# A change to a kernel

A Trainium2 kernel in Tile. Each change is traced through the code before it is run; then its result is given, and at the end why.

## The inputs

From the reference program:

~~~python
D_MODEL = 1024
BATCH = 1
SEQ = 1024
DEPTH = 1
DEC_BATCH = 8
DEC_SEQ = 16
PAST_LEN = 128
CHUNK = 64
LEFT_CHUNKS = 8
ATTN_REACH = LEFT_CHUNKS * CHUNK
N_HEADS_A = 8
HEAD_DIM_A = 64
D_A = N_HEADS_A * HEAD_DIM_A
REL_CLIP = 128
N_REL = 2 * REL_CLIP + 1
MLP_CHUNK = 128
N_GROUPS_B = 4
D_B = 512
GROUP_DIM_B = D_B // N_GROUPS_B
D_FF = ((8 * D_MODEL // 3 + 255) // 256) * 256
CONV_W = 3
N_BRANCH = 2
D_IN = 3 * D_A + 2 * D_B + N_BRANCH * D_MODEL
EPS = 1e-6
kernel_name = 'streaming_band_attn_spatial_gating_convffn'
_first_inputs = setup_inputs
_narrow_inputs = setup_inputs
~~~

The reference program's inputs, by name, type and shape:

~~~text
x_prompt: float32 [1, 1024, 1024]
x_sample: float32 [8, 16, 1024]
cache_attn_k: float32 [1, 8, 128, 8, 64]
cache_attn_v: float32 [1, 8, 128, 8, 64]
cache_ffn_conv: float32 [1, 8, 2, 2816]
c_prompt: float32 [1, 1024]
c_sample: float32 [8, 1024]
norm1_g: float32 [1, 1024]
norm2_g: float32 [1, 1024]
w_ada: float32 [1, 1024, 6144]
b_ada: float32 [1, 6144]
w_in: float32 [1, 1024, 4608]
q_norm_g: float32 [1, 64]
k_norm_g: float32 [1, 64]
rel_bias: float32 [1, 8, 257]
v_norm_g: float32 [1, 512]
w_spatial: float32 [1, 4, 128, 128]
b_spatial: float32 [1, 4, 128]
w_out_a: float32 [1, 512, 1024]
w_out_b: float32 [1, 512, 1024]
w_out: float32 [1, 1024, 1024]
w_ffn_in: float32 [1, 1024, 5632]
ffn_conv_w: float32 [1, 3, 2816]
ffn_conv_b: float32 [1, 2816]
w_ffn_out: float32 [1, 2816, 1024]
~~~

## The kernel

This version passes the check below. Parts that the changes do not touch are left out, as marked.

~~~python
from contextlib import ExitStack
from itertools import zip_longest
import concourse.bass as bass
import concourse.tile as tile
from concourse import mybir
from concourse._compat import with_exitstack
from concourse.masks import make_identity
F32 = mybir.dt.float32
F32R = mybir.dt.float32r
AF = mybir.ActivationFunctionType
ALU = mybir.AluOpType
AX = mybir.AxisListType
P = 128
D = 1024
KD = D // P
SEQ = 1024
NTP = SEQ // P
NT = NTP + 1
TOK = NT * P
CH = 384
NC = TOK // CH
QB = TOK // 4
DB, DS = 8, 16
H, DH = 8, 64
DA = H * DH
NPAIR = H // 2
NREL = 257
BAND = 640
DFF = 2816
NF = DFF // P
EPS = 1e-6
NEG = -1.0e30
@with_exitstack
def tile_layer(ctx: ExitStack, tc: tile.TileContext, io):
# ... lines 35 to 37 left out
    const = ctx.enter_context(tc.tile_pool(name="const", bufs=1))
    xp = ctx.enter_context(tc.tile_pool(name="xp", bufs=1))
    wp = ctx.enter_context(tc.tile_pool(name="wp", bufs=9))
    wst = ctx.enter_context(tc.tile_pool(name="wst", bufs=5))
    slot = ctx.enter_context(tc.tile_pool(name="slot", bufs=14))
    psums = ctx.enter_context(ExitStack())
    banks = {}
    def psum_phase(mm, tp, s):
        psums.close()
        pl = psums.enter_context(tc.tile_pool(name=f"psum{mm}{tp}{s}", bufs=1, space=bass.MemoryType.PSUM))
        banks.update(pool=pl, mm=mm, tp=tp, s=s)
    psum_phase(3, 3, 1)
    dram = ctx.enter_context(tc.tile_pool(name="dram", bufs=1, space=bass.MemoryType.DRAM))
    def dap(t, off, ap):
        return bass.AP(tensor=t.tensor, offset=t.offset + off, ap=ap)
    def stile(n, name, dt=F32):
        t = slot.tile([P, 1152], dt, tag="s", name=name)
        return t[:, :n]
    def mmps(name, n=512):
        return banks["pool"].tile([P, 512], F32, tag="mm", name=name, bufs=banks["mm"])[:, :n]
    def tpps(name, n=512):
        return banks["pool"].tile([P, 512], F32, tag="tp", name=name, bufs=banks["tp"])[:, :n]
    def sps2(name):
        return banks["pool"].tile([P, 2, 512], F32, tag="s", name=name, bufs=banks["s"])
    def split(hi, lo, src, eng=None):
        act.activation(hi, src, AF.Copy)
        (eng or dve).tensor_tensor(lo, src, hi.bitcast(F32), ALU.subtract)
    def load_w(src, shape, name, eng=None):
        n = 1
        for s in shape:
            n *= s
        st = wst.tile([P, 512], F32, tag="wst", name=f"{name}s")
        dst = st[:, :n]
        if len(shape) == 2:
            dst = dst.rearrange("p (a b) -> p a b", a=shape[0])
        if len(shape) == 3:
            dst = dst.rearrange("p (c a b) -> p c a b", c=shape[0], a=shape[1])
            for i in range(shape[0]):
                sp.dma_start(dst[:, i], src[:, i])
        else:
            sp.dma_start(dst, src)
        w = wp.tile([P, 2, 512], F32R, tag="w", name=name)
        split(w[:, 0, :n], w[:, 1, :n], st[:, :n], eng)
        return w
    def mm3(ps, pairs):
        n = len(pairs)
        for i, (ah, al, bh, bl) in enumerate(pairs):
            pe.matmul(ps, lhsT=ah, rhs=bh, start=(i == 0), stop=False)
            pe.matmul(ps, lhsT=ah, rhs=bl, start=False, stop=False)
            pe.matmul(ps, lhsT=al, rhs=bh, start=False, stop=(i == n - 1))
    def mm_tok(ps, xT, w, t, n):
        c, o = divmod(t * P, CH)
        hi, lo = xT[0][c], xT[1][c]
        mm3(ps, [(hi[:, k, o:o + P], lo[:, k, o:o + P], w[k][:, 0, :n], w[k][:, 1, :n]) for k in range(len(w))])
    def mm_feat(ps, xT, w, o, c):
        hi, lo = xT[0][c], xT[1][c]
        mm3(ps, [(w[k][:, 0, o:o + P], w[k][:, 1, o:o + P], hi[:, k, :], lo[:, k, :]) for k in range(len(w))])
    def new_xT(name):
        return [[xp.tile([P, KD, CH], F32R, tag=f"x{a}{c}", name=f"{name}{a}{c}") for c in range(NC)] for a in range(2)]
    ident = const.tile([P, P], F32, name="ident")
    make_identity(nc, ident)
    mhalf = const.tile([P, 4], F32, name="mhalf")
    pool.memset(mhalf, -0.5)
    def rstd_of(ss, n, width, pl, name):
        r = pl.tile([P, n], F32, tag=f"rs{n}", name=name, bufs=3)
        pool.tensor_scalar(r, ss, 1.0 / width, EPS, ALU.mult, ALU.add)
        pool.tensor_tensor(r, r, mhalf[:, 0:n], ALU.pow)
        return r
    NPAR = 2 * KD + KD + KD + 4 * NF + 1
    parT = const.tile([P, P], F32, name="parT")
    G2 = const.tile([P, KD, 9], F32, name="G2")
    S2 = const.tile([P, KD, 9], F32, name="S2")
    ada_d = dram.tile([3, P, 512], F32, name="ada_d")
    mb_d = dram.tile([KD, P, TOK], F32, name="mb_d")
    ga_d = dram.tile([KD, P, TOK], F32, name="ga_d")
    x1_d = dram.tile([TOK, D], F32, name="x1_d")
    aT_d = [dram.tile([P, TOK], F32, name=f"aT_d{f}") for f in range(NF)]
    rel_d = dram.tile([H, 512], F32, name="rel_d")
    relx_d = dram.tile([H, P, 512], F32, name="relx_d")
    x_p = io["x_prompt"].rearrange("b s d -> (b s) d")
    x_s = io["x_sample"].rearrange("b s d -> (b s) d")
    def xrows(t):
        return x_p[t * P:(t + 1) * P, :] if t < NTP else x_s
    w_in = io["w_in"][0]
    w_ada = io["w_ada"][0]
    cond = ctx_h.enter_context(tc.tile_pool(name="cond", bufs=1))
    cT = cond.tile([P, KD, 32], F32, name="cT")
    bp = ctx_h.enter_context(tc.tile_pool(name="bp", bufs=1))
    G1 = bp.tile([P, KD, 9], F32, name="G1")
    S1 = bp.tile([P, KD, 9], F32, name="S1")
    craw = stile(D, "craw")
    parr = cond.tile([P, P], F32, name="parr")
# ... lines 130 to 132 left out
    def load_x(c):
        buf = xp.tile([P, 3, D], F32, tag=f"x{c}2", name=f"xin{c}") if c < 2 else None
        for t in range(3 * c, 3 * c + 3):
            xts[t] = stile(D, f"x{t}") if buf is None else buf[:, t - 3 * c, :]
            sp.dma_start(xts[t], xrows(t))
            little()
            yield
    small = []
    def little():
        if small:
            sp.dma_start(*small.pop(0))
    def feat_rows(t):
        return t.rearrange("o (f p) -> (o f) p", p=P)
# ... lines 146 to 153 left out
    def load_ada(q):
        for u in (0, 2, 1, 3):
            dst = stile(D, f"adaw0_{q}_{u}").rearrange("p (k n) -> p k n", k=4)
            c0 = (u // 2) * D + q * 256
            r0 = (u % 2) * 512
            sp.dma_start(dst, w_ada[r0:r0 + 512, c0:c0 + 256].rearrange("(k r) n -> r k n", k=4))
            little()
            ada_u[q, u] = dst
            yield
    def both(*gens):
        for _ in zip_longest(*gens):
            pass
    both(load_ada(0), load_x(0))
    def load_block(src, n0, n, name, nk=KD, eng=None):
        return [load_w(src[k * P:(k + 1) * P, n0:n0 + n], [n], f"{name}_{k}", eng) for k in range(nk)]
    def load_pairs(src, n0, name, nk=KD):
        w = []
        for k in range(0, nk, 2):
            t = load_w(src[k * P:(k + 2) * P, n0:n0 + 256].rearrange("(k r) n -> r k n", k=2), [2, 256], f"{name}_{k}")
            w += [t[:, :, 0:256], t[:, :, 256:512]]
        return w
# ... lines 175 to 177 left out
    ps = tpps("cps")
# ... lines 179 to 181 left out
    def normalise(xt, pl, jk, nm):
        ss = pl.tile([P, 1], F32, tag="ss", name=f"{nm}ss", bufs=4)
        act.activation(jk, xt, AF.Square, accum_out=ss)
        r = rstd_of(ss, 1, D, pl, f"{nm}r")
        dve.tensor_scalar(xt, xt, r, None, ALU.mult)
    def transpose_k(c, k, xs, nm):
        ps = tpps(f"{nm}ps{c}_{k}", CH)
        for i in range(3):
            pe.transpose(ps[:, i * P:(i + 1) * P], xs[i][:, k * P:(k + 1) * P], ident)
        return ps
    def modulate(xT, c, k, x, G, S, pl, nm, tag="modt", bufs=3):
        npr = CH if c < NC - 1 else CH - P
        t = pl.tile([P, CH], F32, tag=tag, name=f"{nm}t{c}_{k}", bufs=bufs)
# ... lines 195 to 221 left out
    def ada_T(sb, g):
        pst = tpps(f"adat{g}")
        for b in range(4):
            pe.transpose(pst[:, b * P:(b + 1) * P], sb[:, b * P:(b + 1) * P], ident)
        return pst.rearrange("p (b j r) -> p j b r", b=4, j=4)
    def bc9(v):
        return v.unsqueeze(2).to_broadcast([P, KD, 9])
    h1T = new_xT("h1T")
    wv = []
    NE = 5
    vbps = [mmps(f"vbps{t}") for t in range(3)]
    jps = sps2("jps").rearrange("p a b -> p (a b)")
    def mm_tok_k(ps, xT, w, t, k, n):
        c, o = divmod(t * P, CH)
        ah, al = xT[0][c][:, k, o:o + P], xT[1][c][:, k, o:o + P]
        pe.matmul(ps, lhsT=ah, rhs=w[:, 0, :n], start=(k == 0), stop=False)
        pe.matmul(ps, lhsT=ah, rhs=w[:, 1, :n], start=False, stop=False)
        pe.matmul(ps, lhsT=al, rhs=w[:, 0, :n], start=False, stop=(k == KD - 1))
    def vb_early(q, c):
        for k in (2 * q, 2 * q + 1):
            for t in range(3 * c, min(3 * c + 3, NE)):
                mm_tok_k(vbps[t], h1T, wv[k], t, k, 512)
    def load_wv(q):
        for k in (2 * q, 2 * q + 1):
            wv.append(load_w(w_in[k * P:(k + 1) * P, 2048:2560], [512], f"wv_{k}", pool))
    def ada_mm(q):
        ps = tpps(f"adaps0_{q}", P)
        for k in range(KD):
            for j in range(4):
                pe.matmul(ps[32 * j:32 * j + 32, :], lhsT=cT[:, k, :], rhs=ada_u[q, 2 * (j // 2) + k // 4][:, k % 4, (j % 2) * P:(j % 2 + 1) * P], start=(k == 0), stop=(k == KD - 1))
        return ps
    def shift_scale(q, ps):
        sb = bp.tile([P, P], F32, tag="adasb", name=f"adasb0_{q}", bufs=2)
        dve.tensor_copy(sb, ps)
        pst = tpps(f"adat0_{q}", P)
        pe.transpose(pst, sb, ident)
        pv = pst.rearrange("p (j r) -> p j r", j=4)
        qs = slice(2 * q, 2 * q + 2)
        def per_feature(v):
            return v[:, qs].unsqueeze(2).to_broadcast([P, 2, 9])
        dve.tensor_tensor(G1[:, qs, :], pv[:, 2:4, 0:9], per_feature(adab[:, KD:]), ALU.add)
        dve.tensor_tensor(G1[:, qs, :], G1[:, qs, :], per_feature(n1g), ALU.mult)
        dve.tensor_tensor(S1[:, qs, :], pv[:, 0:2, 0:9], per_feature(adab[:, 0:KD]), ALU.add)
    def modulate_q(c, q):
        for k in (2 * q, 2 * q + 1):
            modulate(h1T, c, k, xk[c][k], G1, S1, bp, "h1")
    xk = []
    ps0 = ada_mm(0)
    ps = tpps("parps")
# ... lines 271 to 278 left out
    qgc = const.tile([P, 1], F32, name="qgc")
# ... lines 280 to 334 left out
    if True:
        vg = bp.tile([P, 512], F32, name="vg")
        sp.dma_start(vg, dap(io["v_norm_g"], 0, [[0, P], [1, 512]]))
        bsp = bp.tile([P, 4, P], F32, name="bsp")
# ... lines 339 to 341 left out
        wsT = bp.tile([P, 4, P], F32, name="wsT")
        ps = tpps("wsps")
# ... lines 344 to 347 left out
        wss = bp.tile([P, 4, P], F32, name="wss")
# ... lines 349 to 352 left out
        def mix_tile(t, vn):
            ws = wsT if t < NTP else wss
            mp = tpps(f"mixps{t}")
            for g in range(4):
                pe.matmul(mp[:, g * P:(g + 1) * P], lhsT=vn[:, g * P:(g + 1) * P], rhs=ws[:, g, :], start=True, stop=True)
            for g in range(4):
                md, ms, bs = mix[g][:, t * P:(t + 1) * P], mp[:, g * P:(g + 1) * P], bsp[:, g, :]
                if t == NTP:
                    md, ms = md.rearrange("p (b s) -> p b s", b=DB), ms.rearrange("p (b s) -> p b s", b=DB)
                    bs = bsp[:, g, 0:DS].unsqueeze(1).to_broadcast([P, DB, DS])
                dve.tensor_tensor(md, ms, bs, ALU.add)
# ... lines 364 to 371 left out
        for t in range(NT):
# ... lines 373 to 377 left out
            gv = bp.tile([P, 512], F32, tag="gv", name=f"gv{t}", bufs=2)
            act.activation(gv, ps, AF.Gelu_apprx_tanh)
            vn = bp.tile([P, 512], F32, tag="vn", name=f"vn{t}", bufs=2)
            ss = bp.tile([P, 1], F32, tag="ss", name=f"vss{t}", bufs=4)
# ... lines 382 to 391 left out
        for g in range(4):
# ... lines 393 to 395 left out
            for c in range(NC):
# ... lines 397 to 399 left out
                u = bp.tile([P, 512], F32, tag="gv", name=f"u{g}_{c}", bufs=2)[:, :CH]
# ... lines 401 to 435 left out
        for _ in ada_steps:
# ... lines 437 to 439 left out
    with tc.tile_pool(name="atp", bufs=1) as atp:
        kg = atp.tile([P, DH], F32, name="kg")
# ... lines 442 to 447 left out
        def out_rows(new, cached, t, c0, n):
            if t < NTP:
                return io[new].rearrange("o b s h d -> (o b s) (h d)")[(t - 4) * P:(t - 3) * P, c0:c0 + n]
            return io[cached].rearrange("o b s h d -> (o b s) (h d)")[:, c0:c0 + n]
# ... lines 452 to 469 left out
        def project_qk(p):
# ... lines 471 to 495 left out
            for t in range(NT):
                ps = mmps(f"qkps{p}_{t}", 2 * P)
                mm_tok(ps, h1T, w, t, 2 * P)
                qk = atp.tile([P, 2 * P], F32, tag="qk", name=f"qk{p}_{t}", bufs=3)
                act.activation(qk, ps, AF.Square)
                ss = atp.tile([P, 4], F32, tag="ss4", name=f"ss{p}_{t}", bufs=3)
# ... lines 502 to 515 left out
        def softmax_rows(s, ssum, m):
            dve.tensor_scalar(m, m, -1.0, None, ALU.mult)
            act.activation(s, s, AF.Exp, bias=m, accum_out=ssum)
            dve.reciprocal(ssum, ssum)
            dve.tensor_scalar(s, s, ssum, None, ALU.mult)
        def load_bias(p):
            bias = []
            for e in range(2):
                h = 2 * p + e
                b = atp.tile([P, BAND], F32, tag="bias", name=f"bias{h}", bufs=2)
                for i in range(2):
                    sp.dma_start(b[:, 192 * i:192 * (i + 1)], dap(rel_d, h * 512, [[0, P], [1, 192]]))
                sp.dma_start(b[:, 384:640], dap(relx_d, h * P * 512 + 254, [[511, P], [1, 256]]))
                pool.memset(b[0:64, 576:640], NEG)
                pool.memset(b[64:128, 0:64], NEG)
                bias.append(b)
            return bias
        def halves(e):
            return slice(64 * e, 64 * e + 64), slice(64 - 64 * e, 128 - 64 * e)
        qls = [atp.tile([P, 2, P], F32R, name=f"ql{i}") for i in range(2)]
        for ql in qls:
            pool.memset(ql.bitcast(F32), 0.0)
        def queries(p, t):
            qd = atp.tile([P, 2, P], F32R, tag="qd", name=f"qd{p}_{t}", bufs=2)
            ql = qls[t % 2]
            q = qf[:, t * P:(t + 1) * P]
            asked.add((p, t))
            act.activation(qd, q.unsqueeze(1).to_broadcast([P, 2, P]), AF.Copy)
            for e in range(2):
                hs, os_ = halves(e)
                pool.tensor_tensor(ql[hs, e, :], q[hs], qd[hs, e, :].bitcast(F32), ALU.subtract)
                dve.tensor_copy(qd[os_, e, :], q[hs])
            return qd, ql
        def attend(p, t, e, out):
# ... lines 550 to 556 left out
            L = min(BAND, (t + 1) * P)
# ... lines 558 to 568 left out
            s = atp.tile([P, BAND], F32, tag="sc", name=f"sc{p}_{t}_{e}", bufs=2)
            st = atp.tile([P, 4], F32, tag="st", name=f"st{p}_{t}_{e}", bufs=5)
# ... lines 571 to 573 left out
            pT = atp.tile([P, BAND], F32, tag="pT", name=f"pT{p}_{t}_{e}", bufs=3)
# ... lines 575 to 590 left out
        def sample_setup():
            qs = stile(DB * NPAIR * 32 + P, "qbd")
            bc, bn = qs[:, DB * NPAIR * 32:], atp.tile([P, DS], F32, name="bn")
# ... lines 594 to 603 left out
        def sample(b):
# ... lines 605 to 621 left out
            s = atp.tile([P, BAND], F32, tag="sc", name=f"ssc{b}", bufs=2)
            st = atp.tile([P, 4], F32, tag="st", name=f"sst{b}", bufs=5)
# ... lines 624 to 632 left out
            pT = atp.tile([P, BAND], F32, tag="pT", name=f"spT{b}", bufs=3)
# ... lines 634 to 640 left out
            ob = atp.tile([P, P], F32, tag="qk", name=f"sob{b}", bufs=3)
# ... lines 642 to 649 left out
        def gate_a(blk):
            wg = load_pairs(w_in, 2560 + 256 * blk, f"wga{blk}")
            for i in range(2):
                for c in range(NC):
                    ps = mmps(f"gaps{blk}_{i}_{c}", CH)
                    mm_feat(ps, h1T, wg, i * P, c)
                    g = wst.tile([P, 512], F32, tag="wst", name=f"ga{blk}_{i}_{c}")[:, :CH]
                    act.activation(g, ps, AF.Copy)
                    sp.dma_start(ga_d[2 * blk + i, :, c * CH:(c + 1) * CH], g)
                    yield
        for _ in project_v(0):
# ... lines 661 to 666 left out
        for _ in range(NT):
# ... lines 668 to 670 left out
        def rest(p):
            return [(qks[p], 0.3)] * 2
        def qk(p, n=NT):
            return [(qks[p], 2.7)] * n
        def gate(n):
            return [(gates, 3.9)] * n
# ... lines 677 to 681 left out
        live = []
        def step():
            for g in list(live):
                if next(g, live) is live:
                    live.remove(g)
# ... lines 687 to 706 left out
        while live:
            step()
    def gate_rows(g, j, gp, gs):
        base = (g * P + 32 * j) * 512
        sp.dma_start(gp, dap(ada_d, base, [[0, P], [1, 512]]))
        for b in range(DB):
            sp.dma_start(gs[DS * b:DS * (b + 1), :], dap(ada_d, base + (1 + b) * 512, [[0, DS], [1, 512]]))
# ... lines 714 to 728 left out
    with tc.tile_pool(name="mp", bufs=1) as mp_:
        for j in range(KD):
# ... lines 731 to 737 left out
            for c in range(NC):
# ... lines 739 to 741 left out
                m = mp_.tile([P, CH], F32, tag="m", name=f"m{j}_{c}", bufs=3)
# ... lines 743 to 745 left out
    NV = 306
    def staged(name, n=512):
        return wst.tile([P, 512], F32, tag="wst", name=name)[:, :n]
    class Operands:
        def __init__(self, u):
            self.u, self.g, self.r = u, {}, {}
        def raws(self, names):
            for n in names:
                self.r[n] = stile(4 * QB, f"raw{n}{self.u}").rearrange("p (k n) -> p k n", k=4)
        def slots(self, names):
            for n in names:
                self.g[n] = [stile(4 * QB, f"op{n}{self.u}", F32R).rearrange("p (k n) -> p k n", k=4)]
        def chunks(self, c, names):
            ts = [xp.tile([P, 10, QB], F32R, tag=f"x{a}{c}", name=f"op{self.u}{a}{c}") for a in range(2)]
            for i, n in enumerate(names[:4]):
                self.g[n] = [ts[i // 2][:, 4 * (i % 2):4 * (i % 2) + 4, :]]
            self.g[names[4]] = [t[:, 8:10, :] for t in ts]
        def at(self, op, k):
            r = []
            for part in "hl":
                g = self.g[op + part]
                r.append(g[0][:, k, :] if len(g) == 1 else g[k // 2][:, k % 2, :])
            return r
        def sum(self, dst, x, y, op, a=0, b=QB):
            dve.tensor_tensor(*(self.r[n][:, :, a:b] for n in (dst, x, y)), op)
        def split(self, op, src):
            h, l, r = self.g[op + "h"], self.g[op + "l"], [self.r[src]]
            n = max(len(h), len(l))
            for i in range(n):
                hh, ll, rr = (g[i] if len(g) == n else g[0][:, 2 * i:2 * i + 2, :] for g in (h, l, r))
                act.activation(hh, rr, AF.Copy)
                dve.tensor_tensor(ll, rr, hh.bitcast(F32), ALU.subtract)
        def modulated(self, name, k, x, o, on_act=True):
            t = self.r[name][:, k % 4, o:o + x.shape[-1]]
            if on_act:
                act.activation(t, x, AF.Identity, bias=S2[:, k, 0:1], scale=G2[:, k, 0:1])
            else:
                dve.tensor_scalar(t, x, G2[:, k, 0:1], S2[:, k, 0:1], ALU.mult, ALU.add)
        def modulated_samples(self, name, h, x, o):
            t = self.r[name][:, :, o:o + P].rearrange("p k (b s) -> p k b s", b=DB)
            ks = slice(4 * h, 4 * h + 4)
            for v, src, op in ((G2, x.rearrange("p (k b s) -> p k b s", k=4, b=DB), ALU.mult), (S2, t, ALU.add)):
                dve.tensor_tensor(t, src, v[:, ks, 1:9].unsqueeze(3).to_broadcast([P, 4, DB, DS]), op)
    def x1_T(ts, k, nm):
        ps = tpps(f"h2ps{nm}_{k}", P * len(ts))
        for i, t in enumerate(ts):
            pe.transpose(ps[:, i * P:(i + 1) * P], x1[t][:, k * P:(k + 1) * P], ident)
        return ps
    opnd = [Operands(0), Operands(1)]
    RAWS = ["11", "12", "21", "22"]
    SUMS = {"S1": ("S1", "21", "22", ALU.add), "S3": ("21", "11", "21", ALU.subtract), "S2": ("11", "S1", "11", ALU.subtract), "S4": ("12", "12", "11", ALU.subtract)}
    HOME = {"A11": "11", "A12": "12", "A22": "22", "S1": "S1", "S3": "21", "S2": "11", "S4": "12"}
    def sums(o, names, a=0, b=QB):
        for n in names:
            o.sum(*SUMS[n], a, b)
    def low_slot(o, n):
        o.slots([n + "l"])
        o.split(n, HOME[n])
    def transposed(tag, t, h):
        ps = tpps(f"h2ps{tag}_{h}")
        for i in range(4):
            pe.transpose(ps[:, i * P:(i + 1) * P], x1[t][:, (4 * h + i) * P:(4 * h + i + 1) * P], ident)
        return ps
    def between():
        o = opnd[0]
        yield 2, True, 0.65, 0.0
        o.raws(RAWS[:2])
        for k in range(KD):
            o.modulated(RAWS[k // 4], k, x1_T((0, 1, 2), k, "0")[:, 0:QB], 0)
            yield 2, True, 0.65, 0.0
        o.raws(RAWS[2:])
        o.chunks(0, ("A11h", "A11l", "A12h", "A12l", "A22h"))
        o.split("A11", "11")
        yield 2, True, 1.3, 1.4
        o.split("A12", "12")
        yield 4, True, 0.65, 0.0
        for k in range(KD):
            o.modulated(RAWS[2 + k // 4], k, x1_T((2, 3, 4), k, "1")[:, 32:32 + QB], 0)
            yield 4, True, 0.65, 0.0
        o.raws(["S1"])
        for n in ("S1", "S3", "S2", "S4"):
            sums(o, (n,))
            yield 4, True, 0.0, 1.4
        for n in ("S2", "S1"):
            o.slots((n + "h", n + "l"))
            o.split(n, HOME[n])
            yield 4, True, 1.3, 1.4
        yield 5, False, 1.3, 1.4
        o.chunks(1, ("S3h", "S3l", "A22l", "S4h", "S4l"))
        for n in ("S3", "A22", "S4"):
            o.split(n, HOME[n])
            yield 5, False, 1.3, 1.4
        o = opnd[1]
        o.raws(RAWS)
        yield 6, True, 0.95, 0.0
        for k in range(KD):
            ps = x1_T((4, 5, 6), k, "2")
            o.modulated(RAWS[k // 4], k, ps[:, 64:64 + QB], 0)
            o.modulated(RAWS[2 + k // 4], k, ps[:, 64 + QB:], 0)
            yield 6, True, 0.95, 0.0
        for n in ("A11", "A12"):
            o.slots((n + "h", n + "l"))
            o.split(n, HOME[n])
            yield 6, True, 1.3, 1.4
        o.raws(["S1"])
        yield 8, True, 0.0, 1.4
        for h in range(2):
            o.modulated_samples(RAWS[2 + h], h, transposed("S", NTP, h), QB - P)
            yield 8, True, 0.0, 1.4
        sums(o, ("S1", "S3"), QB - P, QB)
        yield 8, True, 0.0, 1.4
        sums(o, ("S2", "S4"), QB - P, QB)
        yield 8, True, 0.0, 1.4
    def last_tile():
        o = opnd[1]
        for h in range(2):
            ps = transposed("L", last, h)
            for i in range(4):
                o.modulated(RAWS[2 + h], 4 * h + i, ps[:, i * P:(i + 1) * P], 32, i % 2 == 0)
        yield
        sums(o, ("S1", "S3", "S2", "S4"), 0, QB - P)
        o.chunks(2, ("A22h", "A22l", "S1h", "S3h", "S2h"))
        low_slot(o, "S2")
        yield
        low_slot(o, "S1")
        yield
        low_slot(o, "S3")
        yield
        o.split("A22", "22")
        yield
        o.slots(["S4h"])
        low_slot(o, "S4")
        yield
    g1pool = ExitStack()
    ow = g1pool.enter_context(tc.tile_pool(name="ow", bufs=1))
    g1p, g1s, junk2 = (ow.tile([P, D], F32, name=n) for n in ("g1p", "g1s", "junk2"))
    for j in range(2):
        gate_rows(1, j, g1p[:, 512 * j:512 * (j + 1)], g1s[:, 512 * j:512 * (j + 1)])
    x1 = [stile(D, f"x1_{t}") for t in range(NT)]
    w_o = io["w_out"][0]
    wfi = io["w_ffn_in"][0].rearrange("(h k p) (a n) -> h p k a n", h=2, p=P, a=2)
    def up_weights(f, W):
        raw = {}
        for h in range(2):
            for a in range(2):
                t = staged(f"b{f}_{h}{a}")
                sp.dma_start(t.rearrange("p (k n) -> p k n", k=4), wfi[h, :, :, a, f * P:(f + 1) * P])
                raw[h, a] = t
        b11, b12, b21, b22 = raw[0, 0], raw[0, 1], raw[1, 0], raw[1, 1]
        def put(name, src):
            w = wp.tile([P, 2, 512], F32R, tag="w", name=f"w{name}_{f}")
            split(w[:, 0, :], w[:, 1, :], src)
            W[name] = w
        put("B11", b11)
        yield
        put("B21", b21)
        t3 = staged(f"t3_{f}")
        pool.tensor_tensor(t3, b22, b12, ALU.subtract)
        pool.tensor_tensor(b12, b12, b11, ALU.subtract)
        t1 = b12
        yield
        t2 = staged(f"t2_{f}")
        pool.tensor_tensor(t2, b22, t1, ALU.subtract)
        put("T2", t2)
        yield
        put("T1", t1)
        pool.tensor_tensor(b21, b21, t2, ALU.subtract)
        yield
        put("T3", t3)
        yield
        put("T4", b21)
        yield
        put("B22", b22)
        yield
    W = [{} for _ in range(NF)]
    ws = [up_weights(f, W[f]) for f in range(NF)]
    last = NTP - 1
    by_hand = ctx.enter_context(ExitStack())
    by_hand.enter_context(tc.manual_schedule(engines={pe.engine, act.engine, dve.engine}))
    passes = [(0, range(5)), (1, range(NT)), (0, (5, 6, 8, 7))]
    def wo_tiles(blk, i, wo):
        for k in range(KD):
            wo.append(load_w(w_o[k * P:(k + 1) * P, 512 * blk:512 * (blk + 1)], [512], f"wo{i}_{k}"))
            yield
    scaled_at = {}
    later = []
    step_n, halves_done = 0, [0] * NT
    credit = {"act": 0.0, "dve": 0.0}
    fill = between()
    item = next(fill)
    def spend(a, d):
        credit["act"] -= a
        credit["dve"] -= d
    def fill_in(e):
        while e is not None and min(credit.values()) > 0:
            t, scaled, a, d = e
            if not ((scaled_at.get(t, 1 << 20) <= step_n) if scaled else halves_done[t] == 2):
                break
            spend(a, d)
            e = next(fill, None)
        return e
    def scale_tile(t, ss):
        r = rstd_of(ss, 1, D, ow, f"x1n{t}r")
        later.append((step_n + 3, lambda: dve.tensor_scalar(x1[t], x1[t], r, None, ALU.mult)))
        scaled_at[t] = step_n + 5
    def square_tile(t):
        ss = ow.tile([P, 1], F32, tag="ss", name=f"x1n{t}ss", bufs=4)
        act.activation(junk2, x1[t], AF.Square, accum_out=ss)
        later.append((step_n + 1, lambda: scale_tile(t, ss)))
    def do_later():
        for e in [e for e in later if e[0] <= step_n]:
            later.remove(e)
            e[1]()
    wos = [[] for _ in passes]
    loads = [wo_tiles(blk, i, wos[i]) for i, (blk, _) in enumerate(passes)] + [ws[0]]
    for _ in loads[0]:
        pass
    for i, (blk, tiles) in enumerate(passes):
        for t in tiles:
            bs = slice(512 * blk, 512 * (blk + 1))
            xr = ow.tile([P, 512], F32, tag="xr", name=f"xr{blk}_{t}", bufs=4)
            sp.dma_start(xr, xrows(t)[:, bs])
# ... lines 968 to 970 left out
            for k in range(KD):
                w = wos[i][k]
                for n, (a, b) in enumerate(((hi, 0), (hi, 1), (lo, 0))):
                    pe.matmul(ps, lhsT=a[:, k, o:o + P], rhs=w[:, b, :], start=(k == n == 0), stop=(k == KD - 1 and n == 2))
                step_n += 1
                for e in credit:
                    credit[e] = min(credit[e] + 0.72, 2.0)
                if t == tiles[-1] and next(loads[i + 1], loads) is not loads:
                    spend(0.63, 0.69)
                do_later()
                item = fill_in(item)
            gt = g1p if t < NTP else g1s
            dve.tensor_tensor(x1[t][:, bs], ps, gt[:, bs], ALU.mult)
            (pool if i < 2 else dve).tensor_tensor(x1[t][:, bs], x1[t][:, bs], xr, ALU.add)
            spend(0.0, 0.7 if i < 2 else 1.4)
            halves_done[t] += 1
            if halves_done[t] == 2:
                spend(1.25, 0.75)
                sp.dma_start(x1_d[t * P:(t + 1) * P, :], x1[t])
                later.append((step_n + 2, lambda t=t: square_tile(t)))
    for _ in fill:
        pass
    while later:
        step_n += 1
        do_later()
    for _ in ws[0]:
        pass
    g1pool.close()
    fp = ctx.enter_context(tc.tile_pool(name="fp", bufs=1))
    glast = fp.tile([P, 512], F32, name="glast")
    ccT = fp.tile([P, 3, P], F32, name="ccT")
    def vtile(name, n=QB):
        return fp.tile([P, NV], F32, tag="v", name=name, bufs=16)[:, :n]
# ... lines 1004 to 1007 left out
    for i in range(3):
        n = min(P, 2 * DB * NF - i * P)
        sp.dma_start(ccr[0:n, i, :], ccsrc[i * P:i * P + n, :])
    ps = tpps("ccps")
    for i in range(3):
        pe.transpose(ps[:, i * P:(i + 1) * P], ccr[:, i, :], ident)
    dve.tensor_copy(ccT, ps[:, 0:3 * P].rearrange("p (a b) -> p a b", a=3))
    ccv = ccT.rearrange("p a b -> p (a b)")[:, 0:2 * DB * NF].rearrange("p (b j f) -> p f b j", b=DB, j=2)
    pool.memset(glast[:, 18 * NF:], 0.0)
    glv = glast[:, 0:18 * NF].rearrange("p (r f) -> p f r", f=NF)
    def product(ps, u, op, w, begin):
        n = 0
        for k in range(4):
            hi, lo = opnd[u].at(op, k)
            ks = slice(k * P, (k + 1) * P)
            for wj, x in ((0, hi), (0, lo), (1, hi)):
                pe.matmul(ps, lhsT=w[:, wj, ks], rhs=x, start=(begin and n == 0), stop=(n == 11), skip_group_check=True)
                n += 1
    halo = [None]
    def gate_rows_in(f, c, fill):
        gp = vtile(f"gp{f}_{c}", NV)
        if c == 0:
            pool.memset(gp[:, 0:2], 0.0)
        else:
            pool.tensor_copy(gp[:, 0:2], halo[0][:, QB:QB + 2])
        halo[0] = gp
        npr = min(QB, SEQ - c * QB)
        fill(gp[:, 2:2 + npr], 0, npr)
        sg = None
        if npr < QB:
            sg = gp[:, npr + 2:npr + 2 + DB * 18].rearrange("p (b s) -> p b s", b=DB)
            fill(sg[:, :, 2:18], npr, QB)
            dve.tensor_copy(sg[:, :, 0:2], ccv[:, f, :, :])
            dve.tensor_copy(glv[:, f, 0:2], gp[:, npr:npr + 2])
            dve.tensor_copy(glv[:, f, 2:18].rearrange("p (b j) -> p b j", b=DB), sg[:, :, 16:18])
        return gp, sg, npr
    def conv(f, c, gp, sg, npr):
        w0, w1, w2, bb = convw[:, 0, f:f + 1], convw[:, 1, f:f + 1], convw[:, 2, f:f + 1], convb[:, f:f + 1]
        gc = vtile(f"gc{f}_{c}")
        parts = [(gp[:, 0:npr], gp[:, 1:npr + 1], gp[:, 2:npr + 2], gc[:, :npr])]
        if sg is not None:
            parts.append((sg[:, :, 0:16], sg[:, :, 1:17], sg[:, :, 2:18], gc[:, npr:].rearrange("p (b s) -> p b s", b=DB)))
        for a0, a1, a2, g in parts:
            act.activation(g, a0, AF.Identity, bias=bb, scale=w0)
            dve.scalar_tensor_tensor(g, a1, w1, g, ALU.mult, ALU.add)
            dve.scalar_tensor_tensor(g, a2, w2, g, ALU.mult, ALU.add)
        act.activation(gc, gc, AF.Gelu_apprx_tanh)
        return gc
    def gated(f, c, gc, up):
        dve.tensor_tensor(gc, gc, up, ALU.mult)
        sp.dma_start(aT_d[f][:, c * QB:(c + 1) * QB], gc)
    def unit(f, u, W):
        ca, cb = 2 * u, 2 * u + 1
        X, Y, Z = (mmps(f"{n}{f}_{u}", QB) for n in "XYZ")
        product(X, u, "A11", W["B11"], True)
        x1c = vtile(f"x1c{f}_{u}")
        act.activation(x1c, X, AF.Copy)
        yield
        product(Y, u, "A12", W["B21"], True)
        def sum_in(dst, a, b):
            y, x = Y[:, a:b], x1c[:, a:b]
            if len(dst.shape) == 3:
                y, x = (v.rearrange("p (b s) -> p b s", b=DB) for v in (y, x))
            dve.tensor_tensor(dst, y, x, ALU.add)
# ... lines 1072 to 1086 left out
        def copy_in(dst, a, b):
            src = X[:, a:b]
            if len(dst.shape) == 3:
                src = src.rearrange("p (b s) -> p b s", b=DB)
            act.activation(dst, src, AF.Copy)
        gcb = conv(f, cb, *gate_rows_in(f, cb, copy_in))
        gated(f, cb, gcb, upb)
        yield
        product(Z, u, "S4", W["B22"], False)
        dve.tensor_tensor(u2, Z, u2, ALU.add)
        gated(f, ca, gca, u2)
        yield
    def conv_rows():
        tp = tpps("glt")
        for i in range(4):
            pe.transpose(tp[:, i * P:(i + 1) * P], glast[:, i * P:(i + 1) * P], ident)
        glo = staged("glo").rearrange("p (i n) -> p i n", i=4)
        dve.tensor_copy(glo, tp.rearrange("p (i n) -> p i n", i=4))
# ... lines 1105 to 1109 left out
        for i in range(1, 4):
            n = min(P, 18 * NF - i * P)
            sp.dma_start(cs_[i * P - n0:i * P - n0 + n, :], glo[0:n, i, :])
    def down_steps():
        for g in range(3):
            ts = range(3 * g, 3 * g + 3)
            acc, ops = {}, {}
            def weights(f):
                a = load_w(aT_d[f][:, g * CH:(g + 1) * CH], [CH], f"a{g}_{f}")
                w = [load_w(wfo[f * P:(f + 1) * P, hf * 512:(hf + 1) * 512], [512], f"wfo{g}_{f}_{hf}") for hf in range(2)]
                ops[f] = a, w
            def step(f, t, hf):
                a, w = ops[f]
                o = slice((t - 3 * g) * P, (t - 3 * g + 1) * P)
                if f == 0:
                    acc[t, hf] = mmps(f"fops{t}_{hf}")
                for i, (x, y) in enumerate(((0, 0), (0, 1), (1, 0))):
                    pe.matmul(acc[t, hf], lhsT=a[:, x, o], rhs=w[hf][:, y, :], start=(f == 0 and i == 0), stop=(f == NF - 1 and i == 2))
            weights(0)
            for f in range(NF - 2):
                if f:
                    weights(f)
                for t in ts:
                    for hf in range(2):
                        step(f, t, hf)
                        if g == 0 and f == 0:
                            yield
                if g == 0 and f == 0:
                    conv_rows()
                    g2p, g2s = stile(D, "g2p"), stile(D, "g2s")
                    for j in range(2):
                        gate_rows(2, 2 + j, g2p[:, 512 * j:512 * (j + 1)], g2s[:, 512 * j:512 * (j + 1)])
            for f in (NF - 2, NF - 1):
                weights(f)
            for t in ts:
                xr = stile(D, f"x1r{t}")
                sp.dma_start(xr, x1_d[t * P:(t + 1) * P, :])
                y = stile(D, f"y{t}")
                gt = g2p if t < NTP else g2s
                dst = io["o_yp"].rearrange("b s d -> (b s) d")[t * P:(t + 1) * P, :] if t < NTP else io["o_ys"].rearrange("b s d -> (b s) d")
                for hf in range(2):
                    for f in (NF - 2, NF - 1):
                        step(f, t, hf)
                    hs = slice(512 * hf, 512 * (hf + 1))
                    dve.tensor_tensor(y[:, hs], acc[t, hf], gt[:, hs], ALU.mult)
                    dve.tensor_tensor(y[:, hs], y[:, hs], xr[:, hs], ALU.add)
                    sp.dma_start(dst[:, hs], y[:, hs])
    prev = None
    late = last_tile()
    for f in range(NF):
        nxt = ws[f + 1] if f + 1 < NF else iter(())
        for u in range(2):
            g = unit(f, u, W[f])
            for i in range(5):
                next(g)
                if prev is not None and i < 2:
                    next(prev)
                if f == 0 and (u, i) >= (0, 1):
                    next(late, None)
                if u == 1 or i >= 3:
                    next(nxt, None)
                if (f, u) == (NF - 1, 1) and i >= 2:
                    next(down)
            prev = g
        if f == 0:
# ... lines 1175 to 1177 left out
    for _ in range(2):
        next(prev)
        next(down)
    for _ in down:
        pass
_INS = ["x_prompt", "x_sample", "cache_attn_k", "cache_attn_v", "cache_ffn_conv", "c_prompt", "c_sample",
        "norm1_g", "norm2_g", "w_ada", "b_ada", "w_in", "q_norm_g", "k_norm_g", "rel_bias", "v_norm_g",
        "w_spatial", "b_spatial", "w_out_a", "w_out_b", "w_out", "w_ffn_in", "ffn_conv_w", "ffn_conv_b", "w_ffn_out"]
_OUTS = [("o_yp", (1, 1024, 1024)), ("o_ys", (8, 16, 1024)), ("o_kp", (1, 1, 512, 8, 64)), ("o_vp", (1, 1, 512, 8, 64)),
         ("o_cp", (1, 1, 2, 2816)), ("o_ks", (1, 8, 16, 8, 64)), ("o_vs", (1, 8, 16, 8, 64)),
         ("o_spv", (1, 8, 16, 4, 128)), ("o_cs", (1, 8, 2, 2816))]
def kernel(**inputs):
# ... lines 1190 to 1194 left out
    for name in _INS:
        a = _np.ascontiguousarray(inputs[name])
        arrays[f"in_{name}_dram"] = a
        io[name] = nc.dram_tensor(f"in_{name}_dram", a.shape, mybir.dt.from_np(a.dtype), kind="ExternalInput").ap()
    for name, shape in _OUTS:
        io[name] = nc.dram_tensor(f"{name}_dram", shape, F32, kind="ExternalOutput").ap()
# ... lines 1201 to 1205 left out
~~~

## The check

Each version is built for the chip and then run in the instruction-level simulator with its race detector on. The run must end, and the outputs must be finite and agree with the reference within bounds. A version can fail by a data race, a semaphore race, a deadlock, NaN or inf, wrong values, a read of memory that it has not written, or a refusal by the build. The simulator fills memory that was never written with NaN and refuses most reads of bytes that still belong to an earlier tile. Tile gives a tile its slot at its first write; tiles of one tag take their slots in the order in which the code first writes them, while other ready work may be reordered; a deadlock over slots is found when the kernel is built.

## Change 1, to the kernel above

~~~diff
--- before.py
+++ after.py
@@ -801,72 +801,68 @@
     def low_slot(o, n):
         o.slots([n + "l"])
         o.split(n, HOME[n])
-    def transposed(tag, t, h):
-        ps = tpps(f"h2ps{tag}_{h}")
-        for i in range(4):
-            pe.transpose(ps[:, i * P:(i + 1) * P], x1[t][:, (4 * h + i) * P:(4 * h + i + 1) * P], ident)
-        return ps
+    ORDER = [NTP] + list(range(NTP))
     def between():
         o = opnd[0]
-        yield 2, True, 0.65, 0.0
+        yield 1, True, 0.65, 0.7
         o.raws(RAWS[:2])
+        for h in range(2):
+            ps = tpps(f"h2psS_{h}")
+            for i in range(4):
+                pe.transpose(ps[:, i * P:(i + 1) * P], x1[NTP][:, (4 * h + i) * P:(4 * h + i + 1) * P], ident)
+            o.modulated_samples(RAWS[h], h, ps, 0)
+            yield 1, True, 0.0, 1.4
         for k in range(KD):
-            o.modulated(RAWS[k // 4], k, x1_T((0, 1, 2), k, "0")[:, 0:QB], 0)
-            yield 2, True, 0.65, 0.0
+            o.modulated(RAWS[k // 4], k, x1_T((0, 1), k, "0")[:, 0:QB - P], P)
+            yield 1, True, 0.45, 0.0
         o.raws(RAWS[2:])
+        yield 2, False, 1.3, 1.4
         o.chunks(0, ("A11h", "A11l", "A12h", "A12l", "A22h"))
-        o.split("A11", "11")
-        yield 2, True, 1.3, 1.4
-        o.split("A12", "12")
-        yield 4, True, 0.65, 0.0
+        for n in ("A11", "A12"):
+            o.split(n, HOME[n])
+            yield 3, True, 1.3, 1.4
         for k in range(KD):
-            o.modulated(RAWS[2 + k // 4], k, x1_T((2, 3, 4), k, "1")[:, 32:32 + QB], 0)
-            yield 4, True, 0.65, 0.0
+            o.modulated(RAWS[2 + k // 4], k, x1_T((1, 2, 3), k, "1")[:, 32:32 + QB], 0)
+            yield 3, True, 0.65, 0.0
         o.raws(["S1"])
         for n in ("S1", "S3", "S2", "S4"):
             sums(o, (n,))
-            yield 4, True, 0.0, 1.4
+            yield 3, True, 0.0, 1.4
         for n in ("S2", "S1"):
             o.slots((n + "h", n + "l"))
             o.split(n, HOME[n])
-            yield 4, True, 1.3, 1.4
+            yield 3, True, 1.3, 1.4
         yield 5, False, 1.3, 1.4
         o.chunks(1, ("S3h", "S3l", "A22l", "S4h", "S4l"))
         for n in ("S3", "A22", "S4"):
             o.split(n, HOME[n])
             yield 5, False, 1.3, 1.4
+    def block_pair_1():
         o = opnd[1]
         o.raws(RAWS)
-        yield 6, True, 0.95, 0.0
         for k in range(KD):
-            ps = x1_T((4, 5, 6), k, "2")
+            ps = x1_T((3, 4, 5), k, "2")
             o.modulated(RAWS[k // 4], k, ps[:, 64:64 + QB], 0)
             o.modulated(RAWS[2 + k // 4], k, ps[:, 64 + QB:], 0)
-            yield 6, True, 0.95, 0.0
-        for n in ("A11", "A12"):
-            o.slots((n + "h", n + "l"))
-            o.split(n, HOME[n])
-            yield 6, True, 1.3, 1.4
+            yield
+        for t in (6, 7):
+            if t == 7:
+                for n in ("A11", "A12"):
+                    o.slots((n + "h", n + "l"))
+                    o.split(n, HOME[n])
+                    yield
+            for h in range(2):
+                ps = tpps(f"h2ps{t}_{h}")
+                for i in range(4):
+                    pe.transpose(ps[:, i * P:(i + 1) * P], x1[t][:, (4 * h + i) * P:(4 * h + i + 1) * P], ident)
+                    o.modulated(RAWS[2 + h], 4 * h + i, ps[:, i * P:(i + 1) * P], 32 + P * (t - 6))
+            yield
         o.raws(["S1"])
-        yield 8, True, 0.0, 1.4
-        for h in range(2):
-            o.modulated_samples(RAWS[2 + h], h, transposed("S", NTP, h), QB - P)
-            yield 8, True, 0.0, 1.4
-        sums(o, ("S1", "S3"), QB - P, QB)
-        yield 8, True, 0.0, 1.4
-        sums(o, ("S2", "S4"), QB - P, QB)
-        yield 8, True, 0.0, 1.4
-    def last_tile():
-        o = opnd[1]
-        for h in range(2):
-            ps = transposed("L", last, h)
-            for i in range(4):
-                o.modulated(RAWS[2 + h], 4 * h + i, ps[:, i * P:(i + 1) * P], 32, i % 2 == 0)
-        yield
-        sums(o, ("S1", "S3", "S2", "S4"), 0, QB - P)
+        sums(o, ("S1", "S3", "S2"))
         o.chunks(2, ("A22h", "A22l", "S1h", "S3h", "S2h"))
         low_slot(o, "S2")
         yield
+        sums(o, ("S4",))
         low_slot(o, "S1")
         yield
         low_slot(o, "S3")
@@ -876,6 +872,7 @@
         o.slots(["S4h"])
         low_slot(o, "S4")
         yield
+    nrm = ctx.enter_context(tc.tile_pool(name="nrm", bufs=1))
     g1pool = ExitStack()
     ow = g1pool.enter_context(tc.tile_pool(name="ow", bufs=1))
     g1p, g1s, junk2 = (ow.tile([P, D], F32, name=n) for n in ("g1p", "g1s", "junk2"))
@@ -919,10 +916,9 @@
         yield
     W = [{} for _ in range(NF)]
     ws = [up_weights(f, W[f]) for f in range(NF)]
-    last = NTP - 1
     by_hand = ctx.enter_context(ExitStack())
     by_hand.enter_context(tc.manual_schedule(engines={pe.engine, act.engine, dve.engine}))
-    passes = [(0, range(5)), (1, range(NT)), (0, (5, 6, 8, 7))]
+    passes = [(0, ORDER[:5]), (1, ORDER), (0, ORDER[5:])]
     def wo_tiles(blk, i, wo):
         for k in range(KD):
             wo.append(load_w(w_o[k * P:(k + 1) * P, 512 * blk:512 * (blk + 1)], [512], f"wo{i}_{k}"))
@@ -945,17 +941,18 @@
             e = next(fill, None)
         return e
     def scale_tile(t, ss):
-        r = rstd_of(ss, 1, D, ow, f"x1n{t}r")
+        r = rstd_of(ss, 1, D, nrm, f"x1n{t}r")
         later.append((step_n + 3, lambda: dve.tensor_scalar(x1[t], x1[t], r, None, ALU.mult)))
         scaled_at[t] = step_n + 5
     def square_tile(t):
-        ss = ow.tile([P, 1], F32, tag="ss", name=f"x1n{t}ss", bufs=4)
+        ss = nrm.tile([P, 1], F32, tag="ss", name=f"x1n{t}ss", bufs=4)
         act.activation(junk2, x1[t], AF.Square, accum_out=ss)
         later.append((step_n + 1, lambda: scale_tile(t, ss)))
     def do_later():
         for e in [e for e in later if e[0] <= step_n]:
             later.remove(e)
             e[1]()
+    pair1 = block_pair_1()
     wos = [[] for _ in passes]
     loads = [wo_tiles(blk, i, wos[i]) for i, (blk, _) in enumerate(passes)] + [ws[0]]
     for _ in loads[0]:
@@ -979,6 +976,10 @@
                     spend(0.63, 0.69)
                 do_later()
                 item = fill_in(item)
+                if i == 2 and t == tiles[-1]:
+                    for _ in fill:
+                        pass
+                    next(pair1)
             gt = g1p if t < NTP else g1s
             dve.tensor_tensor(x1[t][:, bs], ps, gt[:, bs], ALU.mult)
             (pool if i < 2 else dve).tensor_tensor(x1[t][:, bs], x1[t][:, bs], xr, ALU.add)
@@ -988,13 +989,15 @@
                 spend(1.25, 0.75)
                 sp.dma_start(x1_d[t * P:(t + 1) * P, :], x1[t])
                 later.append((step_n + 2, lambda t=t: square_tile(t)))
-    for _ in fill:
+    for _ in ws[0]:
         pass
-    while later:
+    n = 0
+    while later or n < 3:
         step_n += 1
         do_later()
-    for _ in ws[0]:
-        pass
+        if n < 3:
+            next(pair1)
+            n += 1
     g1pool.close()
     fp = ctx.enter_context(tc.tile_pool(name="fp", bufs=1))
     glast = fp.tile([P, 512], F32, name="glast")
@@ -1029,24 +1032,25 @@
         if c == 0:
             pool.memset(gp[:, 0:2], 0.0)
         else:
-            pool.tensor_copy(gp[:, 0:2], halo[0][:, QB:QB + 2])
-        halo[0] = gp
-        npr = min(QB, SEQ - c * QB)
-        fill(gp[:, 2:2 + npr], 0, npr)
+            pool.tensor_copy(gp[:, 0:2], halo[0])
+        npr = QB - P if c == 0 else QB
+        halo[0] = gp[:, npr:npr + 2]
+        fill(gp[:, 2:2 + npr], QB - npr, QB)
         sg = None
-        if npr < QB:
+        if c == 0:
             sg = gp[:, npr + 2:npr + 2 + DB * 18].rearrange("p (b s) -> p b s", b=DB)
-            fill(sg[:, :, 2:18], npr, QB)
+            fill(sg[:, :, 2:18], 0, P)
             dve.tensor_copy(sg[:, :, 0:2], ccv[:, f, :, :])
+            dve.tensor_copy(glv[:, f, 2:18].rearrange("p (b j) -> p b j", b=DB), sg[:, :, 16:18])
+        if c == 3:
             dve.tensor_copy(glv[:, f, 0:2], gp[:, npr:npr + 2])
-            dve.tensor_copy(glv[:, f, 2:18].rearrange("p (b j) -> p b j", b=DB), sg[:, :, 16:18])
         return gp, sg, npr
     def conv(f, c, gp, sg, npr):
         w0, w1, w2, bb = convw[:, 0, f:f + 1], convw[:, 1, f:f + 1], convw[:, 2, f:f + 1], convb[:, f:f + 1]
         gc = vtile(f"gc{f}_{c}")
-        parts = [(gp[:, 0:npr], gp[:, 1:npr + 1], gp[:, 2:npr + 2], gc[:, :npr])]
+        parts = [(gp[:, 0:npr], gp[:, 1:npr + 1], gp[:, 2:npr + 2], gc[:, QB - npr:])]
         if sg is not None:
-            parts.append((sg[:, :, 0:16], sg[:, :, 1:17], sg[:, :, 2:18], gc[:, npr:].rearrange("p (b s) -> p b s", b=DB)))
+            parts.append((sg[:, :, 0:16], sg[:, :, 1:17], sg[:, :, 2:18], gc[:, :P].rearrange("p (b s) -> p b s", b=DB)))
         for a0, a1, a2, g in parts:
             act.activation(g, a0, AF.Identity, bias=bb, scale=w0)
             dve.scalar_tensor_tensor(g, a1, w1, g, ALU.mult, ALU.add)
@@ -1112,7 +1116,7 @@
             sp.dma_start(cs_[i * P - n0:i * P - n0 + n, :], glo[0:n, i, :])
     def down_steps():
         for g in range(3):
-            ts = range(3 * g, 3 * g + 3)
+            ts = ORDER[3 * g:3 * g + 3]
             acc, ops = {}, {}
             def weights(f):
                 a = load_w(aT_d[f][:, g * CH:(g + 1) * CH], [CH], f"a{g}_{f}")
@@ -1120,7 +1124,7 @@
                 ops[f] = a, w
             def step(f, t, hf):
                 a, w = ops[f]
-                o = slice((t - 3 * g) * P, (t - 3 * g + 1) * P)
+                o = slice(ts.index(t) * P, (ts.index(t) + 1) * P)
                 if f == 0:
                     acc[t, hf] = mmps(f"fops{t}_{hf}")
                 for i, (x, y) in enumerate(((0, 0), (0, 1), (1, 0))):
@@ -1155,7 +1159,6 @@
                     dve.tensor_tensor(y[:, hs], y[:, hs], xr[:, hs], ALU.add)
                     sp.dma_start(dst[:, hs], y[:, hs])
     prev = None
-    late = last_tile()
     for f in range(NF):
         nxt = ws[f + 1] if f + 1 < NF else iter(())
         for u in range(2):
@@ -1165,7 +1168,7 @@
                 if prev is not None and i < 2:
                     next(prev)
                 if f == 0 and (u, i) >= (0, 1):
-                    next(late, None)
+                    next(pair1, None)
                 if u == 1 or i >= 3:
                     next(nxt, None)
                 if (f, u) == (NF - 1, 1) and i >= 2:
~~~

### Trace

1. Hunks in order.
 - Fill generators: `transposed` goes and `ORDER = [8,0..7]` comes. `between` builds pair 0 from tiles 8, 0 to 3. `block_pair_1` replaces the rest and `last_tile`. Touched: "s" slots (14), "tp" banks, `xp` chunk tags.
 - New pool `nrm` holds "ss" (4) and "rs1" (3).
 - `last` goes, and `passes` follows `ORDER`.
 - `scale_tile` and `square_tile` use `nrm`.
 - `pair1` is created, advanced in the last tile's k loop and three times in the tail; `ws[0]` is drained earlier.
 - `gate_rows_in` and `conv`: samples move from chunk 3 to chunk 0.
 - `down_steps`: `ts` and the slice `o` follow `ORDER`.
 - The main loop advances `pair1` where it advanced `late`.

2. Column layout. The 1152 columns are now S (128) and then prompt 0..1023, cut into four of 288.
 - Chunk 0: `modulated_samples(RAWS[h], h, ps, 0)` fills 0:128. `x1_T((0, 1), k, "0")[:, 0:QB - P]` at offset P gives tokens 0..159 in 128:288.
 - Chunk 1 must start at token 160: tiles 1,2,3 start at 128, and `32:32 + QB` gives 160..447.
 - Chunk 2 must start at 448: tiles 3,4,5 start at 384, and offset 64 gives 448..735.
 - Chunk 3: `ps[:, 64 + QB:]` is 352:384, tokens 736..767, at 0:32. Tile 6 lands at `32 + P * (t - 6)` = 32:160 and tile 7 at 160:288.
 Every raw column is written exactly once, so no NaN column is left.

3. Gating in `between`. Are tiles normalised in program order before they are transposed? The first item waits on `scaled_at[1]`; tiles 8 and 0 precede tile 1 in pass 1, so all three are scaled. Transposes of (1,2,3) follow items that carry tile 3 with `True`. `chunks(0, ...)` overwrites the chunk 0 tags after `yield 2, False`, which needs both halves of tile 2; chunk 0 is tiles 0..2 and pass 2 holds only 4..7. `chunks(1, ...)` follows `yield 5, False`. The operand-selection lines in the pass loop are left out, but 384 columns per chunk fits tiles 3,4,5. Those gates hold.

4. The forced flush. At tile 7, k=0 of pass 2, `for _ in fill` drains `between` without gates. Tile 5 ended eight steps before tile 7 began, so `halves_done[5]` is 2 and the flush cannot overtake a needed read. `item` may then be a stale tuple; `fill_in` spends it and gets None from `next(fill, None)`. Harmless.

5. `pair1` by hand. Eight `next` calls in the last k loop emit k=0..7 from tiles 3,4,5. If tile 5 ended at step n, it is squared at n+2, its rstd made at n+3 and the multiply issued at n+6; tile 7's k=0 is n+9, so it is scaled. Tail iteration 1 (ninth call) emits tile 6: it ended at m, was scaled at m+6, and tile 7's steps reach m+8. Iteration 2 squares tile 7 and splits A11; iteration 3 makes its rstd and splits A12. `later` keeps the loop alive until the multiply at iteration 6. Tile 7's transposes come only with the next call, in the main loop at f=0, i=1. `junk2` is last written in iteration 2, before `g1pool.close()`.

6. Does splitting A11 and A12 before tile 7 lose data? Raws "11" and "12" of pair 1 are complete after the eight k steps; tiles 6 and 7 write only `RAWS[2 + h]`. The sums S3, then S2, read "11" before S2 overwrites it, and S4 = 12 − S2 runs after S2 exists. `low_slot(o, "S2")` comes before S4 but only reads "11". The values are right.

7. Slots, limit 14.
 - Nine x1 plus 11,12,21,22,S1 is 14. S2h,S2l,S1h,S1l need four: x1 of 8,0,1,2 have had their last transposes, and x1[3] is kept. Fits.
 - After the S3, A22 and S4 splits all five raws are free. Live: x1[3..7] (5) + 4 operands = 9. Four new raws make 13.
 - After tiles 3..6 are consumed: x1[7] + 4 + 4 = 9; A11 and A12 add four, 13.
 - Tile 7 consumed: 12. S1 raw 13, S2l 14. S1l needs "11", whose last reader is the S4 sum issued just before. S3l takes the S1 raw, S4h takes "21" and S4l takes "22", each with its readers earlier in the code.
 No tile waits on a later instruction of the hand-ordered engines, so no cycle appears.

8. Operand readiness in the main loop. At f=0 the calls give: i=1 tile 7, i=2 S2, i=3 S1, i=4 S3; then u=1: i=0 A22, i=1 S4. The removed `last_tile` had the same six yields in the same places. Unit u=1 opens with A11, already split. The middle of `unit` is left out, but each operand's slot in the sequence is unchanged.

9. Convolution. For c=0, npr=160: prompt goes to gp 2:162 and `sg` to 162:306, exactly `NV`. `fill(gp..., 128, 288)` and `fill(sg..., 0, 128)` match step 2. Chunk 0 is `ca`, so its fill is presumably `sum_in` (that call is left out); `sum_in` handles a 3-D `dst` by rearranging both sources. `halo[0] = gp[:, npr:npr + 2]` gives tokens 158,159 to chunk 1, and 288:290 for later chunks. `conv` writes `gc[:, QB - npr:]` and `gc[:, :P]`, which cover 288 columns. `glv` rows 0:2 now come from c=3, where gp 288:290 are tokens 1022,1023; rows 2:18 come from c=0. Both precede `conv_rows`, reached on the sixth resumption of `down`, after the last unit ends.

10. Down projection. Group g reads columns g·384; group 0 is [8,0,1] and `ts.index(8)` is 0, so columns 0:128 are samples. Destinations, `gt` and `x1_d` rows go by t. Consistent.

11. PSUM and names. New `tpps` tiles are written by four PE transposes into one bank and read by ACT or DVE, not GpSimd, which the Trainium skill bars from PSUM. The names "S", "6" and "7" do not clash with nm "0", "1", "2". Printed uses of `last` and `transposed` are gone.

12. Space. `nrm` stays open under `fp`. In bytes: xp 6×12288 = 73728, wp 9×4096 = 36864, wst 10240, slot 14×4608 = 64512; sum 185344. fp visible: 2048 + 1536 + 16×1248 = 23552. Visible const is about 1664. Total 210560 against about 212992 usable by the Trainium skill's SBUF figures, leaving 2432. `nrm` takes 7×32 = 224. Further const and fp tiles may sit in omitted lines, so the exact sum cannot be formed; growth is small. In the `ow` phase the same bytes merely move pool.

13. Weights. `ws[0]` yields seven times, and the eight calls in the last k loop already finish it, so the moved drain emits nothing.

14. Weighing. No printed line yields a fault. The riskiest new access is the pair 1 transposes of x1[5] in tile 7's k loop, closed by the multiply queued at `step_n + 3` in `scale_tile`, two steps ahead of them. The remaining doubt is the 224 bytes of `nrm`. The forecast is that the version passes.

Verdict before the run: it passes the check (chance of passing: 82 in 100).

### Result

The version passed the check.

## Why change 1 passed

A near version deadlocked:

~~~text
DeadlockException: Deadlock detected!
Tile t2_1_9616 (needed by I-9617, InstTensorTensor from kernel.py::905) is waiting for a slot of tag 'wst' of pool 'wst' (bufs=5); all of that tag's slots are held by b1_00_9544, b1_01_9546, b1_10_9548, b1_11_9550, t3_1_9574.
Tile opS2l1_9439 (needed by I-9441, InstTensorTensor from kernel.py::777) is waiting for a slot of tag 's' of pool 'slot' (bufs=14); all of that tag's slots are held by opA11h1_9402, opA11l1_9403, opA12h1_9408, opA12l1_9409, opS1h0_9066, opS1l0_9067, opS2h0_9059, opS2l0_9060, raw111_9278, raw121_9279, raw211_9280, raw221_9281, rawS11_9433, x1_7_8473.
[cut]
~~~

From that version to this one:

~~~diff
--- before.py
+++ after.py
@@ -992,9 +992,11 @@
     for _ in ws[0]:
         pass
-    next(pair1)
-    while later:
+    n = 0
+    while later or n < 3:
         step_n += 1
         do_later()
-        next(pair1)
+        if n < 3:
+            next(pair1)
+            n += 1
     g1pool.close()
     fp = ctx.enter_context(tc.tile_pool(name="fp", bufs=1))
~~~

The likeliest place to break was the tail, where `block_pair_1` must not reach tile 7 before the `later` chain has normalised `x1[7]`. After tile 7's last step, the square comes at iteration 2, the rstd at 3 and the multiply at 6. The line `if n < 3` allows three calls: tile 6, A11 and A12. Tile 7's transposes wait for the first `next(pair1, None)` of the main loop, after the loop on `later` has ended.

The near version called `next(pair1)` once before the loop and in each of six iterations, seven in all. Tile 7 was then transposed at iteration 3 and S2l split at iteration 4, with the DVE multiply of `x1[7]` issued only at iteration 6. The message lists 14 holders of tag 's', `x1_7_8473` among them, while `opS2l1_9439` asks for a fifteenth slot. The slot is freed only after the tile's last accessor, and that multiply sits behind the S2l split on hand-ordered DVE: a cycle. This rule is Tile's; the holders come from the message, the order from the code. The 'wst' wait of `t2_1_9616` is likely a consequence.

Had it been built, tile 7 would have been transposed unnormalised (not run).

On a chip. No chip run of this version is shown, and a pass in the simulator leaves that open.

The trace in hindsight. Step 5 decided it, with "Tile 7's transposes come only with the next call"; step 7's count of 13 slots before tile 7 is consumed agrees with the message, which adds `rawS1` as the fourteenth.

Step 14 is false in "two steps ahead of them": the multiply for tile 5 is issued at n+6 and its first transposes at n+9, three steps. It also named `x1[5]` as riskiest; `x1[7]` was. Step 9's "sixth resumption" is right when the first `next(down)` counts as the start: group 0 yields six times, so `conv_rows` runs on the seventh `next`, after the last unit ends.

Step 9's "presumably `sum_in`" and step 12's space rested on left-out lines. The pass settles both for the simulator.

To carry over. When a generator's calls are moved into a loop that also drains delayed work on hand-ordered engines, count the calls against the iteration that issues each tile's last access; a request for its slot issued before that access can deadlock.
